# A change to a kernel

A Trainium2 kernel in raw Bass. Each change is traced through the code before it is run; then its result is given, and at the end why.

## The inputs

From the reference program:

~~~python
D_MODEL = 1024
BATCH = 1
SEQ = 1024
DEPTH = 1
DEC_BATCH = 8
DEC_SEQ = 16
PAST_LEN = 256
CHUNK = 64
N_META = 16
Q_BLOCK = 128
RWKV_HEAD_DIM = 64
RWKV_WIDTH = D_MODEL // 2
RWKV_HEADS = RWKV_WIDTH // RWKV_HEAD_DIM
DECAY_LORA = 64
AAA_LORA = 64
GATE_LORA = 128
DECAY_SCALE = 0.6065306597126334
V_HEAD = 64
MLA_WIDTH = D_MODEL - RWKV_WIDTH
MLA_HEADS = MLA_WIDTH // V_HEAD
Q_LORA = 384
KV_LORA = 256
QK_NOPE = 64
QK_ROPE = 32
ATTN_SCALE = (QK_NOPE + QK_ROPE) ** -0.5
ROPE_THETA = 10000.0
MIX_WIDTH = RWKV_WIDTH + MLA_WIDTH
C_RWKV = 3 * RWKV_WIDTH + DECAY_LORA + AAA_LORA + GATE_LORA
C_MLA = Q_LORA + KV_LORA + QK_ROPE
C_IN = C_RWKV + C_MLA
D_FF = 4 * D_MODEL
LN_EPS = 1e-5
RMS_EPS = 1e-6
GN_EPS = 64e-5
DEEPNORM_ALPHA = (2.0 * DEPTH) ** 0.25
DEEPNORM_BETA = (8.0 * DEPTH) ** -0.25
NEG_INF = -1e30
kernel_name = 'hymba_rwkv7_mla_streaming_encoder_step'
~~~

The reference program's inputs, by name, type and shape:

~~~text
x_prompt: float32 [1, 1024, 1024]
x_sample: float32 [8, 16, 1024]
cache_mla_latent: float32 [1, 8, 256, 256]
cache_mla_rope: float32 [1, 8, 256, 32]
state_rwkv: float32 [1, 8, 8, 64, 64]
state_shift: float32 [1, 8, 1, 1792]
meta_tokens: float32 [16, 1024]
ln_in_g: float32 [1024]
ln_in_b: float32 [1024]
w_in: float32 [1, 1024, 2464]
mu_shift: float32 [1, 1792]
w_decay_up: float32 [1, 64, 512]
decay_base: float32 [1, 512]
w_aaa_up: float32 [1, 64, 512]
aaa_base: float32 [1, 512]
w_gate_up: float32 [1, 128, 512]
k_k: float32 [1, 512]
k_a: float32 [1, 512]
r_k: float32 [1, 512]
gn_g: float32 [1, 512]
gn_b: float32 [1, 512]
q_norm_g: float32 [1, 384]
w_qb: float32 [1, 384, 768]
kv_norm_g: float32 [1, 256]
w_kvb: float32 [1, 256, 1024]
mla_out_g: float32 [1, 512]
w_out: float32 [1, 1024, 1024]
ln1_g: float32 [1, 1024]
ln1_b: float32 [1, 1024]
w_up: float32 [1, 1024, 4096]
w_down: float32 [1, 4096, 1024]
ln2_g: float32 [1, 1024]
ln2_b: float32 [1, 1024]
~~~

## The kernel

This version passes the check below. Parts that the changes do not touch are left out, as marked.

~~~python
from contextlib import ExitStack
import numpy as np
import concourse.bass as bass
from concourse import mybir
F32 = mybir.dt.float32
F32R = mybir.dt.float32r
I32 = mybir.dt.int32
ALU = mybir.AluOpType
ACT = mybir.ActivationFunctionType
X = mybir.AxisListType.X
P = 128
D = 1024
KD = D // P
# ... lines 14 to 20 left out
HEADS, HD = 8, 64
W = HEADS * HD
PAIRS = HEADS // 2
LORA = 64
C_RWKV = 3 * W + 2 * LORA + P
Q_LORA, KV_LORA, ROPE, NOPE = 384, 256, 32, 64
C_IN = C_RWKV + Q_LORA + KV_LORA + ROPE
QH = NOPE + ROPE
# ... lines 29 to 64 left out
def spin(pe, out, w, moving, times):
    for _ in range(times):
        pe.matmul(out, w, moving, start=True, stop=True)
# ... lines 68 to 78 left out
COLS = [P * (w - (w > META_W)) for w in range(NW)]
# ... lines 80 to 92 left out
def phase_project(nc, io, M):
    with ExitStack() as ctx:
        def sb(name, shape, dt=F32):
            return ctx.enter_context(nc.sbuf_tensor(name, shape, dt))
        S = Semaphores(nc, io["semaphores"], "a_")
# ... lines 98 to 101 left out
        ident = sb("a_ident", [P, P])
# ... lines 103 to 127 left out
        def _(sp):
# ... lines 129 to 181 left out
            sp.dma_start(ident[:, :], io["ident"]).then_inc(S("ident_landed"), 16)
# ... lines 183 to 195 left out
            for dst, src in mix_loads(io, M):
                sp.dma_start(dst, src).then_inc(S("weights_landed"), 16)
# ... lines 198 to 260 left out
        def _(dve):
            step = Steps(dve, S("dve_step"))
            def w_low(c, slot):
                dve.wait_ge(S("w_hi"), c + 1)
                dve.tensor_tensor(w_lo[slot][:, :, :], w_raw[slot][:, :, :], w_hi[slot][:, :, :].bitcast(F32),
                                  ALU.subtract).then_inc(S("w_lo"), 1)
# ... lines 267 to 279 left out
            def norm(w, t):
# ... lines 281 to 283 left out
                step(dve.scalar_tensor_tensor(h[0:n, :], h[0:n, :], mean[0:n, t, 0:1], g_row[0:n, :],
                                              ALU.subtract, ALU.mult))
                dve.scalar_tensor_tensor(h[0:n, :], h[0:n, :], rstd[0:n, t:t + 1], b_row[0:n, :], ALU.mult, ALU.add)\
                   .then_inc(S("h_ready"), 1)
            def h_low(w):
# ... lines 289 to 291 left out
                for b in range(2):
                    dve.wait_ge(S("h_hi"), 2 * w + b + 1)
                    at = hT[1][:, 4 * b:4 * b + 4, COLS[w]:COLS[w] + n]
                    dve.tensor_tensor(at, pT[2 * (w % 2) + b][:, :, 0:n],
                                      hT[0][:, 4 * b:4 * b + 4, COLS[w]:COLS[w] + n].bitcast(F32), ALU.subtract)\
# ... lines 297 to 321 left out
            for i in range(EARLY):
# ... lines 323 to 325 left out
                step(dve.tensor_tensor(past, past, p_, ALU.subtract))
                step(dve.tensor_tensor(past, past, M["mu"][0:n, :], ALU.mult))
                step(dve.tensor_tensor(p_, p_, past, ALU.add))
        @block.tensor
        def _(pe):
# ... lines 331 to 335 left out
            def turn(w):
                n = tokens(w)[1]
                pe.wait_ge(S("h_ready"), w + 1)
                for b in range(2):
                    if w >= 2:
                        wait_split(w - 2, b)
                    for k in range(4):
                        last = pe.transpose(pT[2 * (w % 2) + b][:, k, 0:n],
                                            x[w % RING][0:n, P * (4 * b + k):P * (4 * b + k + 1)], ident[0:n, 0:n])
# ... lines 345 to 352 left out
            def project(slot, half, w):
                n = tokens(w)[1]
                at = slice(COLS[w], COLS[w] + n)
                parts = [(hT[0], w_hi[half]), (hT[0], w_lo[half]), (hT[1], w_hi[half])]
                for a, (h, wt) in enumerate(parts):
                    for k in range(KD):
                        last = pe.matmul(pO[slot][0:n, 0:CH], h[:, k, at], wt[:, k, :],
# ... lines 360 to 370 left out
            pe.wait_ge(S("ident_landed"), 16)
            pe.wait_ge(S("x_landed0"), 16)
            spin(pe, pO[3][:, 0:P], ident[:, :], ident[:, :], 11)
# ... lines 374 to 389 left out
OUT_ORDER = (0, 1, 2, 3, 8, 4, 5, 6, 7)
N_TILE = len(OUT_ORDER)
# ... lines 392 to 398 left out
RAW = 4
# ... lines 400 to 411 left out
TURN_AT = {(3, 3): ("mix", 4), (4, 3): ("mix", 5), (4, 5): ("h1", 0), (4, 7): ("h1", 1), (5, 1): ("h1", 2), (5, 3): ("mix", 6),
           (5, 6): ("h1", 3), (6, 1): ("h1", 4), (6, 3): ("mix", 7), (6, 6): ("h1", 5), (7, 3): ("mix", 8), (7, 6): ("h1", 6),
           (8, 6): ("h1", 7)}
def up_order():
    order = [(0, 1), (0, 2), (1, 1), (1, 2), (0, 6), (0, 5), (0, 7), (0, 3), (0, 4)]
    for j in range(1, NJ):
        order += [(j, 6), (j, 5), (j, 7)]
        if j + 1 < NJ:
# ... lines 420 to 425 stand in the diff
        self.at = {jm: q for q, jm in enumerate(self.order)}
        self.copied, self.joined, self.squared = {}, {}, {}
        for j, m in self.order:
            if m in COPIED:
# ... lines 430 to 435 left out
        self.slot, self.after = {}, {}
# ... lines 437 to 453 left out
class DownPlan:
    def __init__(self):
# ... lines 456 to 463 left out
        for i, m in enumerate(DOWN_ORDER):
            for j in range(NJ):
# ... lines 466 to 470 left out
                elif m not in (7, 4):
# ... lines 472 to 488 left out
def phase_mlp(nc, io):
    with ExitStack() as ctx:
        U, G = UpPlan(), DownPlan()
        NQ = len(U.order)
        S = Semaphores(nc, io["semaphores"], "c_")
        ops = nc.dram_tensor("scratch_ops", (len(OPERAND), NJ, P, CUT), F32, kind="Internal").ap()
        sops = nc.dram_tensor("scratch_sample_ops", (NF, P, P), F32, kind="Internal").ap()
# ... lines 496 to 501 stand in the diff
        half, columns = stack(ctx, "hv", [P, 1]), {n: stack(ctx, f"{n}T", [P, KD]) for n in ("ln1_g", "ln1_b")}
        s_raw = [stack(ctx, f"s_raw{i}", [P, P]) for i in range(2)]
        with ExitStack() as below:
            B11, B21 = ([stack(below, f"{n}_{x}", [P, KH, SIDE_T], F32R) for x in ("hi", "lo")] for n in ("B11", "B21"))
            with ExitStack() as o:
                wo_hi, wo_lo = stack(o, "wo_hi", [P, KD, D], F32R), stack(o, "wo_lo", [P, KD, D], F32R)
                with ExitStack() as head:
                    raw = [stack(head, f"raw{i}", [P, D]) for i in range(RAW)]
                HT = {n: stack(o, f"HT{n}", [P, KH, SIDE_T]) for n in ("11", "22", "21", "12")}
                mix = [stack(o, f"mix{i}", [P, D]) for i in range(3)]
# ... lines 512 to 514 left out
                res = {i: stack(o, f"res{i}", [P, D]) for i in (1, 2)}
                stack(o, "gap", [P, 256])
                res.update({i: stack(o, f"res{i}", [P, D]) for i in (3, 0)})
                rows0 = {n: stack(o, f"{n}0", [P, D]) for n in ("ln1_g", "ln1_b")}
            with ExitStack() as u:
# ... lines 520 to 528 left out
        with ExitStack() as d:
# ... lines 530 to 533 left out
            with ExitStack() as t1:
# ... lines 535 to 546 left out
            y = [stack(d, f"y{i}", [P, D]) for i in range(N_TILE)]
            rows2 = {n: stack(d, f"{n}", [P, D]) for n in ("ln2_g", "ln2_b")}
            rows1 = {n: stack(d, f"{n}", [P, D]) for n in ("ln1_g", "ln1_b")}
        B = {1: B11, 2: B21, 3: B22, 4: T4, 5: T1, 6: T2, 7: T3}
        pS = [ctx.enter_context(nc.psum_tensor(f"c_p{i}", [P, 2, 512], F32)) for i in range(4)]
        pY, pU = [pS[i // 2][:, i % 2, :] for i in range(6)], [pS[3][:, i, :] for i in range(2)]
# ... lines 553 to 555 left out
        w_out, w_down = io["w_out"][0], io["w_down"][0]
        turns = []
        for i in range(4):
            turns += [("mix", i, u) for u in range(2)]
        for kind, i in TURN_AT.values():
            turns += [(kind, i, u) for u in range(2)]
        turns += [("h1", 8, u) for u in range(2)]
        turn_no = {key: q for q, key in enumerate(turns)}
        split_no = {key: n + 1 for n, key in enumerate(k for k in turns if k[0] == "mix")}
        copy_no = {key: n + 1 for n, key in enumerate(k for k in turns if k[0] == "h1")}
        N_COPY = len(copy_no)
        LOW_UNITS = [k for k in turns if k[0] == "h1" and k[1] <= 4]
        side_no = {key: n + 1 for n, key in enumerate(LOW_UNITS)}
        N_SIDE = len(LOW_UNITS)
        def turned(kind, i, u):
            return turn_no[kind, i, u] + 1
        def places(i):
            T = OUT_ORDER[i]
# ... lines 574 to 578 left out
        def y_rows(T):
            if T == SAMPLE_TILE:
                return io["o_y_s"].rearrange("b t d -> (b t) d")
            return io["o_y_p"][0, P * T:P * (T + 1), :]
        def h_rows(T):
# ... lines 584 to 589 stand in the diff
            j, m = U.order[q]
            first, second = up_raw[raw_of(j, 0)], up_raw[raw_of(j, 1)]
            return {1: first[:, 0:KH, :], 2: first[:, KH:KD, :], 3: first[:, KH:KD, :], 4: second[:, KH:KD, :],
                    5: w_sum[0][:, :, :], 6: w_sum[1][:, :, :], 7: second[:, 0:KH, :]}[m]
        def w_sum_no(j, m):
# ... lines 595 to 607 left out
        block = ctx.enter_context(nc.Block())
        @block.sync
        def _(sp):
            def load_mix(i):
# ... lines 612 to 622 stand in the diff
                    sp.wait_ge(S(f"h1_stored{i % RES_RING}"), 16 * (i // RES_RING))
                sp.dma_start(of(i)[:, :], h_rows(OUT_ORDER[i])).then_inc(S(f"h_landed{i % RES_RING}"), 16)
            def store_h1(i):
                sp.wait_ge(S("h1_normed"), i + 1)
                sp.dma_start(h_rows(OUT_ORDER[i]), of(i)[:, :]).then_inc(S(f"h1_stored{i % RES_RING}"), 16)
            def load_up(j, f):
                if j >= 2:
                    sp.wait_ge(S("up_lo"), U.at[j - 2, 4 if f else 3] + 1)
                sp.dma_start(up_raw[raw_of(j, f)][:, :, :], w_up[:, :, P * (NJ * f + j):P * (NJ * f + j + 1)])\
                  .then_inc(S(f"up_landed{raw_of(j, f)}"), 16)
            def store_op(j, name, src):
                sp.dma_start(ops[op_row[name], j], src).then_inc(S(f"h_stored{j % 2}"), 16)
            def part(j, c):
                return hid[j % 2][:, QUADRANT[c], 0:CUT]
# ... lines 637 to 651 stand in the diff
            load_out(6)
            load_out(7)
            load_h(1)
            load_h(2)
# ... lines 656 to 658 left out
            for i in (4, 5, 6, 7):
                load_mix(i)
# ... lines 661 to 663 left out
            load_mix(8)
# ... lines 665 to 670 left out
            sp.wait_ge(S("turned"), turned("mix", 6, 1))
# ... lines 672 to 675 left out
            sp.wait_ge(S("turned"), turned("mix", 7, 1))
            load_up(0, 1)
            store_h1(5)
            sp.wait_ge(S("turned"), turned("mix", 8, 1))
# ... lines 680 to 691 left out
            def load_down_r(m, j, src):
# ... lines 693 to 700 left out
                sp.dma_start(d_r[r % DR_RING][:, :], src).then_inc(S(f"r_landed{r % DR_RING}"), 16)
# ... lines 702 to 726 left out
            for j in range(NJ):
# ... lines 728 to 741 left out
                if j == NJ - 2:
                    sp.wait_ge(S("up_lo"), NQ)
                    sp.wait_ge(S("u_done"), U.at[NJ - 1, 2] + 1)
# ... lines 745 to 787 left out
        def _(pool):
# ... lines 789 to 797 left out
            def w_sums(j):
# ... lines 799 to 801 left out
                if j:
                    pool.wait_ge(S("up_lo"), U.at[j - 1, 5] + 1)
# ... lines 804 to 807 left out
                if j:
                    pool.wait_ge(S("up_lo"), U.at[j, 1] + 1)
                pool.tensor_tensor(w_sum[1][:, :, :], w_sum[0][:, :, :], first[:, 0:KH, :], ALU.subtract)\
                    .then_inc(S("w_summed"), 1)
                pool.tensor_tensor(second[:, 0:KH, :], first[:, 0:KH, :], second[:, 0:KH, :], ALU.subtract)\
                    .then_inc(S("w_summed"), 1)
                pool.wait_ge(S("w_summed"), 4 * j + 2)
                pool.wait_ge(S("up_lo"), U.at[j, 2] + 1)
                pool.tensor_tensor(first[:, KH:KD, :], first[:, KH:KD, :], w_sum[1][:, :, :], ALU.subtract)\
                    .then_inc(S("w_summed"), 1)
            def h_sums(j):
# ... lines 819 to 824 left out
                pool.tensor_tensor(h_sum[1][:, :], h_sum[0][:, :], c["11"], ALU.subtract).then_inc(S("h_summed"), 1)
                pool.tensor_tensor(c["12"], c["11"], c["12"], ALU.subtract).then_inc(S("h_summed"), 1)
                pool.wait_ge(S("h_summed"), 4 * j + 2)
                pool.wait_ge(S("squared"), U.squared[j, "21"])
                pool.tensor_tensor(h_sum[2][:, :], c["21"], h_sum[1][:, :], ALU.subtract).then_inc(S("h_summed"), 1)
# ... lines 830 to 835 left out
            for m in (1, 6, 7, 4):
                for j in range(NJ):
                    if m == 1:
                        pool.wait_ge(S("db_lo"), G.op_no[1, j, 1] + 1)
                        pool.tensor_tensor(t1_raw[j][:, :], down_raw(1, j, 1), t1_raw[j][:, :], ALU.subtract)\
# ... lines 841 to 844 left out
                    if m == 6:
                        pool.wait_ge(S("db_lo"), G.op_no[6, j, 0] + 1)
                        pool.wait_ge(S("t_summed"), G.summed(1, j))
                        pool.tensor_tensor(t2_raw[j][:, :], t2_raw[j][:, :], t1_raw[j][:, :], ALU.subtract)\
                            .then_inc(S("t_summed"), 1)
                    if m in (7, 4):
# ... lines 851 to 853 left out
                        pool.wait_ge(S("db_lo"), G.op_no[(5, j, 0) if m == 7 else (6, j, 2)] + 1)
                        x, t = d_r[r % DR_RING][:, :], t2_raw[j][:, :]
                        pool.tensor_tensor(t1_raw[j][:, :] if m == 7 else t, t if m == 7 else x, x if m == 7 else t, ALU.subtract)\
                            .then_inc(S("t_summed"), 1)
# ... lines 858 to 865 stand in the diff
                    if i >= 4:
                        act.wait_ge(S("out_summed"), i - 3)
                    q = turn_no["mix", i, u]
                    act.activation(zT[i % 4][0][:, KH * u:KH * u + KH, :], pU[q % 2].rearrange("p (k n) -> p k n", k=KH),
                                   ACT.Copy).then_inc(S("zT_hi"), 1)
            def h1_copies(i):
                for u in range(2):
                    act.wait_ge(S("turned"), turned("h1", i, u))
                    bank = pU[turn_no["h1", i, u] % 2].rearrange("p (k n) -> p k n", k=KH)
                    if i < 7:
                        for half, src, cols in places(i):
                            if half == 0:
                                act.activation((B11, B21)[u][0][:, :, cols], bank[:, :, src], ACT.Copy).then_inc(S("side_hi"), 1)
                        for half, src, cols in places(i):
                            last = act.activation(HT[quarter(u, half)][:, :, cols], bank[:, :, src], ACT.Copy)
                    else:
                        act.wait_ge(S("ln1_g_turned"), 16)
                        act.wait_ge(S("ln1_b_turned"), 16)
                        for k in range(KH):
                            c = slice(KH * u + k, KH * u + k + 1)
                            for half, src, cols in places(i):
                                last = act.activation(HT[quarter(u, half)][:, k, cols], bank[:, k, src], ACT.Identity,
                                                      scale=columns["ln1_g"][:, c], bias=columns["ln1_b"][:, c])
                    last.then_inc(S("h1_copied"), 1)
            def up_high(q):
# ... lines 891 to 893 left out
                elif m == 4:
# ... lines 895 to 900 left out
            def copy_out(q):
# ... lines 902 to 906 left out
                elif m == 1:
# ... lines 908 to 912 left out
            def high(dst, src, cols, done):
                act.activation(dst[0][:, :, cols], src[:, :, cols], ACT.Copy).then_inc(S(done), 1)
# ... lines 915 to 920 left out
            for kind, t in TURN_AT.values():
                if kind == "mix":
# ... lines 923 to 925 left out
                if (kind, t) == ("h1", 6):
# ... lines 927 to 932 left out
            act.wait_ge(S("h1_copied"), copy_no["h1", 7, 1])
# ... lines 934 to 953 left out
            def down_a_high(a):
# ... lines 955 to 957 left out
                elif a < DA_RING:
                    act.wait_ge(S("u_done"), U.at[NJ - 1, 2 if a < 2 else 5] + 1)
# ... lines 960 to 962 left out
            def down_b_high(m, j, x=0):
# ... lines 964 to 966 left out
                elif m == 5:
                    act.wait_ge(S("t_summed"), G.summed(1, j))
                elif m == 6 and x == 0:
                    act.wait_ge(S(f"t2_landed{j % 8}"), 16 * (j // 8 + 1))
                elif m in (7, 4) or x == 2:
# ... lines 972 to 977 left out
                else:
                    act.wait_ge(S("u_done"), U.at[NJ - 1, 2 if b < 5 else 3] + 1)
# ... lines 980 to 1008 left out
                    if m in WIDE:
                        sample_high(m, j)
        @block.vector
        def _(dve):
# ... lines 1013 to 1019 stand in the diff
                    dve.wait_ge(S("zT_hi"), split_no["mix", i, u])
                    ks = slice(KH * u, KH * u + KH)
                    dve.tensor_tensor(zT[i % 4][1][:, ks, :], pU[turn_no["mix", i, u] % 2].rearrange("p (k n) -> p k n", k=KH),
                                      zT[i % 4][0][:, ks, :].bitcast(F32), ALU.subtract).then_inc(S("zT_lo"), 1)
            def side_low(i):
                cols = places(i)[0][2]
                for u in range(2):
                    dve.wait_ge(S("side_hi"), side_no["h1", i, u])
                    dve.wait_ge(S("h1_copied"), copy_no["h1", i, u])
                    hi, lo = (B11, B21)[u]
                    dve.tensor_tensor(lo[:, :, cols], HT[quarter(u, 0)][:, :, cols], hi[:, :, cols].bitcast(F32), ALU.subtract)\
                       .then_inc(S("side_lo"), 1)
            def residual(i):
                dve.wait_ge(S(f"h_landed{i % RES_RING}"), 16 * (i // RES_RING + 1))
                dve.wait_ge(S("out_summed"), i + 1)
                for half in range(2):
                    x = of(i)[:, 512 * half:512 * half + 512]
                    dve.scalar_tensor_tensor(x, x, ALPHA, pY[2 * (i % 3) + half], ALU.mult, ALU.add).then_inc(S("h1_summed"), 1)
# ... lines 1038 to 1052 left out
            def normalise(x, t, done):
                dve.tensor_scalar(x, x, mean[:, t, 0:1], rstd[:, t:t + 1], ALU.subtract, ALU.mult).then_inc(S(done), 1)
            def finish(x, t, g, b, done):
                step(dve.scalar_tensor_tensor(x, x, mean[:, t, 0:1], g, ALU.subtract, ALU.mult))
                dve.scalar_tensor_tensor(x, x, rstd[:, t:t + 1], b, ALU.mult, ALU.add).then_inc(S(done), 1)
            def h1(i):
                dve.wait_ge(S("h1_summed"), 2 * i + 2)
                moments(of(i), i)
                scales(i, i + 1)
                spread(i)
            def spread(i):
                if i < 7:
                    dve.wait_ge(S("ln1_g_landed"), 16)
                    dve.wait_ge(S("ln1_b_landed"), 16)
                    finish(of(i)[:, :], i, rows0["ln1_g"][:, :], rows0["ln1_b"][:, :], "h1_normed")
                else:
                    normalise(of(i)[:, :], i, "h1_normed")
            def differences(i):
                cols = places(i)[-1][2]
                dve.wait_ge(S("h1_copied"), copy_no["h1", i, 1])
                dve.wait_ge(S("side_lo"), N_SIDE)
                dve.tensor_tensor(HT["11"][:, :, cols], HT["12"][:, :, cols], HT["11"][:, :, cols], ALU.subtract)\
                   .then_inc(S("T1_summed"), 1)
                dve.wait_ge(S("T1_summed"), i - 3)
                dve.tensor_tensor(HT["12"][:, :, cols], HT["22"][:, :, cols], HT["12"][:, :, cols], ALU.subtract)\
                   .then_inc(S("T3_summed"), 1)
            def up_low(q):
                dve.wait_ge(S("up_hi"), q + 1)
                hi, lo = up_op[q % A_RING]
                dve.tensor_tensor(lo[:, :, :], up_source(q), hi[:, :, :].bitcast(F32), ALU.subtract).then_inc(S("up_lo"), 1)
            def low(dst, src, cols, name, count):
                dve.wait_ge(S(f"{name}_hi"), count)
                dve.tensor_tensor(dst[1][:, :, cols], src[:, :, cols], dst[0][:, :, cols].bitcast(F32), ALU.subtract)\
                   .then_inc(S(f"{name}_lo"), 1)
            def second_sum(cols, count):
# ... lines 1088 to 1090 left out
                dve.tensor_tensor(HT["22"][:, :, cols], HT["22"][:, :, cols], HT["11"][:, :, cols], ALU.subtract)\
# ... lines 1092 to 1095 left out
            def join(q):
# ... lines 1097 to 1107 left out
                elif m == 4:
# ... lines 1109 to 1118 left out
            for i in range(3):
                dve.wait_ge(S("h1_summed"), 2 * i + 2)
                moments(of(i), i)
# ... lines 1122 to 1128 left out
            h1(3)
# ... lines 1130 to 1133 left out
            h1(4)
            side_low(2)
            residual(5)
            h1(5)
# ... lines 1138 to 1140 left out
            h1(6)
# ... lines 1142 to 1146 left out
            h1(7)
# ... lines 1148 to 1151 left out
            h1(8)
# ... lines 1153 to 1169 left out
            dve.tensor_tensor(HT["21"][:, :, :], HT["21"][:, :, :], HT["22"][:, :, :], ALU.subtract).then_inc(S("T4_summed"), 1)
            dve.wait_ge(S("T4_summed"), 1)
            low(T3, HT["12"], whole, "T3", 1)
            def down_a_low(a):
                dve.wait_ge(S("da_hi"), a + 1)
                hi, lo = d_a[G.a_slot(a)]
                dve.tensor_tensor(lo[:, :], a_raw[a % 4][:, :], hi[:, :].bitcast(F32), ALU.subtract).then_inc(S("da_lo"), 1)
            def down_b_low(m, j, x=0):
# ... lines 1178 to 1180 left out
                dve.tensor_tensor(lo[:, :], down_raw(m, j, x), hi[:, :].bitcast(F32), ALU.subtract).then_inc(S("db_lo"), 1)
            def sample_low(m, j):
# ... lines 1183 to 1185 left out
                dve.tensor_tensor(lo[:, :], s_raw[k % 2][:, :], hi[:, :].bitcast(F32), ALU.subtract).then_inc(S("s_lo"), 1)
# ... lines 1187 to 1233 left out
            def last_tile(T):
# ... lines 1235 to 1238 left out
                for n in range(2):
                    x, cols = half_of(T, n), slice(512 * n, 512 * n + 512)
                    step(dve.scalar_tensor_tensor(x, x, mean[:, T, 0:1], rows2["ln2_g"][:, cols], ALU.subtract, ALU.mult))
# ... lines 1242 to 1281 left out
            posts(len(DOWN_ORDER) - 1)
        @block.tensor
        def _(pe):
            def turn(kind, i, units=(0, 1)):
                for u in units:
# ... lines 1287 to 1301 stand in the diff
                    last.then_inc(S("turned"), 1)
            def out_rows(i, k, free=None):
                hi, lo = zT[i % 4]
                for half in range(2):
                    if free:
                        pe.wait_ge(S("h1_summed"), free + half + 1)
                    n = slice(512 * half, 512 * half + 512)
                    for a, (x, w) in enumerate(((hi, wo_hi), (hi, wo_lo), (lo, wo_hi))):
                        last = pe.matmul(pY[2 * (i % 3) + half], x[:, k, :], w[:, k, n],
# ... lines 1311 to 1313 left out
            def out_tile(i):
                pe.wait_ge(S("zT_lo"), split_no["mix", i, 1])
# ... lines 1316 to 1319 left out
            def product(q, hs=(0, 1)):
                j, m = U.order[q]
                pe.wait_ge(S("up_lo"), q + 1)
                if m in (1, 2, 5):
# ... lines 1324 to 1326 left out
                    elif q < 3:
# ... lines 1328 to 1330 left out
                elif m == 3:
# ... lines 1332 to 1334 left out
                if q < 9:
                    if m in (1, 2):
                        pe.wait_ge(S("side_lo"), N_SIDE)
                    elif m in (6, 5):
                        pe.wait_ge(S("T2_lo" if m == 6 else "T1_lo"), 1 if hs == (0,) else 2)
                    elif m in (7, 4):
# ... lines 1341 to 1344 left out
                for k in range(KH):
                    for a, (w, x) in enumerate(((hi, B[m][0]), (hi, B[m][1]), (lo, B[m][0]))):
                        for h in hs:
                            last = pe.matmul(pS[U.slot[j, m]][:, h, 0:PIECE], w[:, k, :], x[:, k, PIECE * h:PIECE * h + PIECE],
                                             start=m in (1, 2, 5) and k == 0 and a == 0, stop=k == KH - 1 and a == 2,
# ... lines 1350 to 1356 stand in the diff
                spin(pe, pY[5][:, 0:P], ident[:, :], ident[:, :], 3)
            pe.wait_ge(S("zT_lo"), split_no["mix", 2, 1])
            for k in range(KD - 2):
                pe.wait_ge(S("wo_lo"), k + 1)
                for i in range(3):
                    out_rows(i, k)
            turn("mix", 3)
            pe.wait_ge(S("wo_lo"), KD)
            for i in range(3):
# ... lines 1366 to 1373 left out
            turn("h1", 8)
# ... lines 1375 to 1403 left out
            def bank_free(i, p):
# ... lines 1405 to 1409 left out
                elif m == 2:
                    if p < 2:
                        pe.wait_ge(S("posted"), G.posted["S", 1, p])
                    elif p == 2:
                        s = U.busy_last[1]
                        pe.wait_ge(S(U.held[s][0]), U.held[s][1])
                elif m == 5:
# ... lines 1417 to 1458 left out
CHUNK = 64
HALF = -0.5 * DECAY
LEVELS = {META: 3, P: 5}
N_CONST = 6
# ... lines 1463 to 1468 left out
        self.S, self.banks, self.tag, self.number = S, banks, tag, {}
# ... lines 1470 to 1486 left out
    def wait_taken(self, eng, name):
        q = self.number[name]
        eng.wait_ge(self.S(f"{self.tag}_taken{q % len(self.banks)}"), q // len(self.banks) + 1)
ROWS_EARLY = (("k_k", W), ("k_a", W), ("r_k", W), ("gn_g", W), ("gn_b", W), ("kv_norm_g", KV_LORA), ("mla_out_g", W))
def mix_weights(sb):
    M = {
        "const": sb("m_const", [P, N_CONST, P]),
        "cvec": sb("m_cvec", [P, 8]),
        "ind": sb("m_ind", [P, 10]),
        "wdec": sb("m_wdec", [LORA + 1, W]),
        "waaa": sb("m_waaa", [LORA + 1, W]),
        "wgate": sb("m_wgate", [P, W]),
        "w_qb": sb("m_wqb", [P, Q_LORA // P, HEADS * QH]),
        "w_kvb": sb("m_wkvb", [P, 2, HEADS * 2 * HD]),
        "mu": sb("m_mu", [P, C_RWKV]),
        "ring": sb("m_ring", [P, 6, D]), "pr0": sb("m_pr0", [P, C_IN]), "pr": sb("m_pr", [P, C_IN]),
    }
    M["mixed"] = M["ring"][:, 4, :]
    for r, width in ROWS_EARLY:
        M[r] = sb(f"m_{r}", [P, width])
    return M
def mix_weights_late(sb):
    M = {n: sb(f"m_{n}", [P, W]) for n in ("a", "kt", "gate", "bonus", "gate0", "bonus0", "zr", "SA")}
# ... lines 1510 to 1515 left out
def mix_loads(io, M):
    return [
        (M["const"][:, :, :], io["const"].rearrange("m p n -> p m n")),
# ... lines 1519 to 1522 left out
        (M["w_qb"][:, :, :], io["w_qb"][0].rearrange("(k p) n -> p k n", p=P)),
        (M["w_kvb"][:, :, :], io["w_kvb"][0].rearrange("(k p) n -> p k n", p=P)),
        (M["mu"][:, :], bcast(io["mu_shift"][0])),
    ] + [(M[r][:, :], bcast(io[r][0])) for r, _ in ROWS_EARLY]
SAMPLE_AHEAD = ("shift", "norm", "lora", "turn_lora", "key_squares", "key_norm", "lora_up", "decay", "keys", "products")
# ... lines 1528 to 1530 left out
def schedule(vector=False, scalar=False):
# ... lines 1532 to 1539 left out
    ahead = lambda piece, i: [] if i > count else [(s, i, None) for s in piece if i < count or s in SAMPLE_AHEAD]
    steps = [("shift_diff", 0, None), ("squares", 0, None)] + [(s, 0, None) for piece in prepare for s in piece]
    steps += [("turn_sides", 0, None), ("turn", 0, None)]
    for i in range(count):
        beside = [[(s, i - 1, None) for s in (norm[m] if i > 1 else [])]
                  + ahead(prepare[m], i + 1) for m in range(len(prepare))]
# ... lines 1546 to 1577 left out
def phase_mix_prompt(nc, io, M):
    with ExitStack() as ctx:
        def sb(name, shape, dt=F32):
            return ctx.enter_context(nc.sbuf_tensor(name, shape, dt))
        def psum(name, shape):
            return ctx.enter_context(nc.psum_tensor(name, shape, F32))
        S = Semaphores(nc, io["semaphores"], "b_")
# ... lines 1585 to 1622 left out
        J = Jobs(S, [psum(f"b_R{i}", [P, 512]) for i in range(3)], "b")
        ident = M["const"][:, C_IDENT, :]
# ... lines 1625 to 1655 left out
        def _(pe):
# ... lines 1657 to 1663 left out
            def gram(i, jobs, n):
                m = min(n, CHUNK)
                banks = [J.fill(pe, (i, jobs, 0)), spare if jobs == "A" else J.fill(pe, (i, jobs, 1))]
                for x, (lhs, rhs) in enumerate(grams[jobs]):
                    for k in range(PAIRS):
                        for ck in range(1 if n < P else 2):
                            C = rows_of(n, ck)
                            for g in range(2):
                                r, at = slice(HD * g, HD * g + HD), CHUNK * (PAIRS * x + k)
# ... lines 1673 to 1910 left out
        def _(sp):
# ... lines 1912 to 1930 left out
            def store_mix(i):
# ... lines 1932 to 1934 left out
                sp.dma_start(io["mix"][t0 - META:t0 - META + n, :], mixed[:, :]).then_inc(S("mix_stored"), 16)
# ... lines 1936 to 1942 left out
            for i in range(NP):
# ... lines 1944 to 1957 left out
                if i == 2:
                    for dst, src in shifts:
                        sp.dma_start(dst, src).then_inc(S("shift_copied"), 16)
# ... lines 1961 to 1971 left out
        def _(pool):
            step = Steps(pool, S("pool_step"))
            for s, i, v in schedule():
# ... lines 1975 to 1978 left out
                if s == "shift_diff":
                    pool.wait_ge(S("sh_diff"), i + 1 - EARLY)
                    pool.tensor_tensor(prev[0:n, 0:C_RWKV], prev[0:n, 0:C_RWKV], M["mu"][0:n, :], ALU.mult).then_inc(S("sh_mu"), 1)
# ... lines 1982 to 2042 left out
        def _(act):
            for s, i, v in schedule(scalar=True):
# ... lines 2045 to 2056 left out
                if s == "turn_latent":
# ... lines 2058 to 2060 left out
                    src = bank[NOPE:QH, 2 * n:3 * n].unsqueeze(1).to_broadcast([ROPE, HEADS, n])
# ... lines 2062 to 2189 left out
        def _(dve):
            step = Steps(dve, S("dve_step"))
            dve.memset(laT[LORA:LORA + 1, :, :], 1.0).then_inc(S("ones_set"), 1)
            for s, i, v in schedule(vector=True):
# ... lines 2194 to 2260 left out
                if s == "latent_keys":
                    bank = J.take(dve, (i, "kn"))
                    for g in range(2):
                        src = bank[NOPE * g:NOPE * g + NOPE, 0:4 * n].rearrange("p (k n) -> p k n", k=PAIRS)
# ... lines 2265 to 2279 left out
                if s in ("grams", "grams_q"):
                    for name, dst, mask in ((("XC", XC, up_c), ("A", IA, low_c)) if s == "grams" else (("QP", QP, eq_c),)):
                        for g in range(2):
# ... lines 2283 to 2287 left out
                            if name == "A":
                                src, to = heads(bank[0:n, 0:256])[:, :, 0:m], dst[0:n, g:HEADS:2, 0:m]
                                over = mask.bitcast(I32)[0:n, 0:m].unsqueeze(1).to_broadcast([n, PAIRS, m])
                            else:
                                src = bank[0:n, :].rearrange("p (x k d) -> p x k d", x=2, k=PAIRS)[:, :, :, 0:m]
# ... lines 2293 to 2373 left out
SIDE = 2 * DEC_T
# ... lines 2375 to 2402 left out
def phase_mix_sample(nc, io, M):
    with ExitStack() as ctx:
        def sb(name, shape, dt=F32):
            return ctx.enter_context(nc.sbuf_tensor(name, shape, dt))
        def psum(name, shape):
            return ctx.enter_context(nc.psum_tensor(name, shape, F32))
        S = Semaphores(nc, io["semaphores"], "s_")
        B, T = DEC_B, DEC_T
# ... lines 2411 to 2449 left out
        J = Jobs(S, [psum(f"s_R{i}", [P, 512]) for i in range(6)], "s")
        ident = M["const"][:, C_IDENT, :]
# ... lines 2452 to 2474 left out
        def _(pe):
            def turns(name, pieces, rows=P):
                bank = J.fill(pe, name)
                for out, src in pieces(bank):
                    last = pe.transpose(out, src, ident[0:rows, 0:rows])
                J.filled(last)
            for step, v in sample_steps("tensor"):
                if step == "turn_latent":
                    bank = J.fill(pe, "cT")
                    for k in range(2):
                        pe.transpose(bank[:, k * P:k * P + P], c[:, P * k:P * k + P], ident)
                    J.filled(pe.matmul(bank[NOPE:QH, 2 * P:3 * P], kr[:, :], ident, start=True, stop=True))
                    turns("qnT", lambda b: [(b[:, k * P:k * P + P], qn[:, P * k:P * k + P]) for k in range(3)])
                if step == "queries":
                    J.wait_taken(pe, "qnT")
                    for g in range(2):
                        bank = J.fill(pe, ("q", g))
                        for k in range(3):
                            last = pe.matmul(bank[:, 0:4 * QH], qnT[:, k, :], M["w_qb"][:, k, 4 * QH * g:4 * QH * (g + 1)],
                                             start=k == 0, stop=k == 2)
                        J.filled(last)
                if step in ("turn_a", "turn_b"):
                    for name, src in (("KT", w_ex), ("khT", kt)) if step == "turn_a" else (("BT", a), ("RT", w_inc)):
                        turns(name, lambda b: [(b[:, k * P:k * P + P], src[:, P * k:P * k + P]) for k in range(4)])
# ... lines 2499 to 2512 left out
                if step in ("gram_x", "gram_q"):
# ... lines 2514 to 2520 left out
                    for x, (lhs, rhs) in enumerate(grams[name]):
                        for k in range(PAIRS):
                            for j in range(N_SIDE):
                                for g in range(2):
                                    r, at = slice(HD * g, HD * g + HD), SIDE * (PAIRS * x + k)
                                    ends[g] = pe.matmul(banks[g][quarter(j), at:at + SIDE], lhs[r, k, quarter(j)],
# ... lines 2527 to 2577 left out
                if step == "pick":
# ... lines 2579 to 2581 left out
                    for m in range(2):
                        bank = by_side(J.fill(pe, ("zy", m)))
                        for b in range(B):
                            for k in range(2):
                                for g in range(2):
                                    r, at = slice(HD * g, HD * g + HD), slice(T * b, T * b + T)
                                    last = pe.matmul(bank[r, k, :, at], state[r, 2 * m + k, b, :], KR[r, :, 2 * m + k, at],
                                                     start=True, stop=True)
                        J.filled(last)
                if step == "pick_turn":
                    for m in range(2):
                        J.wait_taken(pe, ("zy", m))
                    for x, out in enumerate((Z, Y)):
                        for k in range(PAIRS):
                            last = pe.matmul(out[:, P * k:P * k + P], zyT[:, k, x, :], ident, start=False, stop=True,
# ... lines 2597 to 2630 left out
                if step == "weights":
                    pe.wait_ge(S("p_normed"), v + 1)
                    bank = J.fill(pe, ("PT", v))
                    for k in range(2):
                        pe.transpose(bank[:, P * k:P * k + P], Pb[v % 2][:, P * k:P * k + P], ident)
                    J.filled(pe.transpose(bank[0:T, 2 * P:3 * P], Pb[v % 2][:, PAST:KEYS], ident))
                if step == "context":
# ... lines 2638 to 2640 left out
                    bank = J.fill(pe, ("ctx", v))
# ... lines 2642 to 2647 left out
                if step == "values":
                    for m in range(B):
                        J.wait_taken(pe, ("ctx", m))
# ... lines 2651 to 2658 left out
        def _(sp):
# ... lines 2660 to 2669 left out
                         io["cache_lat"][0, :, 0:P, :].rearrange("b n l -> n b l")).then_inc(S("lat_landed"), 16)
            sp.dma_start(lat[:, 1, :, :], io["cache_lat"][0, :, P:PAST, :].rearrange("b n l -> n b l"))\
              .then_inc(S("lat_landed"), 16)
            for b in range(B):
# ... lines 2674 to 2679 stand in the diff
            for b in range(B):
                sp.wait_ge(S("state_new"), b // 2 + 1)
                sp.dma_start(io["o_state_s"][b].rearrange("(g p) v -> p g v", p=P), state[:, :, b, :])\
                  .then_inc(S("stored"), 16)
            sp.wait_ge(S("rw_out"), 1)
            sp.wait_ge(S("at_out"), 1)
# ... lines 2686 to 2691 stand in the diff
            pool.wait_ge(S("yn_last"), 1)
            pool.tensor_tensor(last_z[:, :], last_z[:, :], M["gn_g"][:, :], ALU.mult).then_inc(S("yg_last"), 1)
            J.wait_taken(pool, ("q", 0))
            J.wait_taken(pool, ("q", 1))
# ... lines 2696 to 2707 left out
        def _(act):
            for s, v in sample_steps("scalar"):
# ... lines 2710 to 2764 left out
                if s == "weights":
                    bank = J.take(act, ("PT", v))
                    if v >= 2:
                        act.wait_ge(S("s_filled"), J.number[("ctx", v - 2)] + 1)
                    act.activation(PTb[v % 2][:, 0:2, :], bank[:, 0:2 * P].rearrange("p (k n) -> p k n", k=2), ACT.Copy)
                    J.taken(act.activation(PTb[v % 2][0:T, 2, :], bank[0:T, 2 * P:3 * P], ACT.Copy), ("PT", v))
                if s == "context":
                    bank = J.take(act, ("ctx", v))
                    J.taken(act.activation(ctxT[:, :, :, v, :], bank[:, 0:2 * P].rearrange("p (k h t) -> p k h t", k=2, h=HEADS),
                                           ACT.Copy), ("ctx", v))
# ... lines 2775 to 2786 left out
        def _(dve):
            step = Steps(dve, S("dve_step"))
            for s, v in sample_steps("vector"):
                if s == "mean_8":
                    step(dve.tensor_reduce(mu8, heads(last_y[:, :]), X, ALU.add))
                    step(dve.tensor_scalar(mu8, mu8, 1.0 / HD, None, ALU.mult))
                    dve.tensor_tensor(heads(last_z[:, :]), heads(last_y[:, :]), bc(mu8), ALU.subtract)\
# ... lines 2794 to 2813 left out
                if s == "turn_queries":
                    for g in range(2):
                        bank = J.take(dve, ("qT", g))
                        src = bank[NOPE:QH, :].rearrange("p (h b t) -> p h b t", h=4, b=B)
                        J.taken(dve.tensor_copy(qropeT[:, :, 4 * g:4 * g + 4, :].rearrange("p b h t -> p h b t"), src),
# ... lines 2819 to 2864 left out
                if s == "mean":
# ... lines 2866 to 2868 left out
                    dve.tensor_tensor(heads(td[:, :]), heads(Y[:, :]), bc(mu8), ALU.subtract).then_inc(S("yc_ready"), 1)
# ... lines 2870 to 2888 left out
def constants():
    at = np.arange(P)
    const, masks = np.zeros((N_CONST, P, P), np.float32), np.zeros((4, P, P), np.float32)
    same = at[:, None] // CHUNK == at[None, :] // CHUNK
    const[C_UPPER] = same & (at[:, None] < at[None, :])
    const[C_UPPER_EQ] = same & (at[:, None] <= at[None, :])
    same = at[:, None] // DEC_T == at[None, :] // DEC_T
    masks[0] = same & (at[:, None] < at[None, :])
    masks[1] = same & (at[:, None] <= at[None, :])
    row, side = at[:, None] % SIDE, np.arange(SIDE)[None, :]
# ... lines 2899 to 2902 left out
    const[C_IDENT] = np.eye(P)
    const[C_UPPER_16] = masks[0]
    own, col = at[:, None] % CHUNK, np.arange(CHUNK)[None, :]
    const[C_PAIR] = np.concatenate([col < own, own < col], 1)
    const[C_EQ_TWICE] = np.concatenate([own <= col, 2.0 * (own == col)], 1)
# ... lines 2908 to 2931 left out
def build(nc, io):
# ... lines 2933 to 2937 left out
    with ExitStack() as ctx:
        def sb(name, shape, dt=F32):
            return ctx.enter_context(nc.sbuf_tensor(name, shape, dt))
        M = mix_weights(sb)
# ... lines 2942 to 2962 left out
    io = {n: nc.dram_tensor(n, a.shape, F32, kind="ExternalInput").ap() for n, a in arrays.items()}
# ... lines 2964 to 2970 left out
~~~

## The check

Each version is built for the chip and then run in the instruction-level simulator with its race detector on. The run must end, and the outputs must be finite and agree with the reference within bounds. A version can fail by a data race, a semaphore race, a deadlock, NaN or inf, wrong values, a read of memory that it has not written, or a refusal by the build. The simulator fills memory that was never written with NaN and refuses most reads of bytes that still belong to an earlier tile. The race detector takes semaphore waits and drains, with what follows from them, as order. Queue order serves between TensorE's matmuls and transposes, except in the row-tile case below; on another engine it does not order a compute instruction's write after an earlier compute instruction's read, whatever the distance. It also counts as data races, when nothing orders them, two engines on one PSUM bank and 32-partition quadrant, reads included; two matmuls from different row tiles of one tiling mode into one bank and quadrant; and two Pool instructions in which different Q7 cores both read or both write the same 16 partitions, the cores being counted from each operand's start partition. A wait on an engine's compute instruction covers its earlier compute instructions. Most reads of SBUF or PSUM bytes last written under another tensor's name are refused, padding included.

## Change 1, to the kernel above

~~~diff
--- before.py
+++ after.py
@@ -420,6 +420,9 @@
             order += [(j + 1, 1), (j + 1, 2)]
         order += [(j, 3), (j, 4)]
     return order
+def ahead_rows(M):
+    w, mu = M["w_qb"][:, :, :].rearrange("p k n -> p (k n)"), M["mu"]
+    return {"mix0": w[:, 0:D], "mix1": w[:, D:2 * D], "wo0": mu[:, 0:D], "ident": M["const"][:, 0, :]}
 class UpPlan:
     def __init__(self):
         self.order = up_order()
@@ -496,6 +499,8 @@
         op_row = {OPERAND[m]: i for i, m in enumerate(OPERAND)}
         def stack(into, name, shape, dt=F32):
             return into.enter_context(nc.sbuf_tensor(f"c_{name}", shape, dt))
+        with ExitStack() as front:
+            ahead = ahead_rows(mix_weights(lambda name, shape: stack(front, f"ahead_{name}", shape)))
         ident = stack(ctx, "ident", [P, P])
         stats, tmp = stack(ctx, "st", [P, N_TILE, 12]), stack(ctx, "t", [P, N_TILE])
         mean, rstd = stack(ctx, "mv", [P, N_TILE, 2]), stack(ctx, "rs", [P, N_TILE])
@@ -584,6 +589,10 @@
             return io["h"][META + P * T:META + P * (T + 1), :]
         def of(i):
             return res[i % RES_RING]
+        def mix_of(i):
+            return ahead[f"mix{i}"] if i < 2 else mix[i % 3][:, :]
+        def out_raw(k):
+            return raw[k % RAW][:, :] if k else ahead["wo0"]
         def raw_of(j, f):
             return 2 * (j % 2) + f
         def up_source(q):
@@ -612,11 +621,11 @@
                 if i >= 3:
                     sp.wait_ge(S("turned"), turned("mix", i - 3, 1))
                 T = OUT_ORDER[i]
-                sp.dma_start(mix[i % 3][:, :], io["mix"][P * T:P * (T + 1), :]).then_inc(S(f"mix_landed{i % 3}"), 16)
+                sp.dma_start(mix_of(i), io["mix"][P * T:P * (T + 1), :]).then_inc(S(f"mix_landed{i % 3}"), 16)
             def load_out(k):
                 if k >= RAW:
                     sp.wait_ge(S("wo_lo"), k - RAW + 1)
-                sp.dma_start(raw[k % RAW][:, :], w_out[P * k:P * (k + 1), :]).then_inc(S(f"wo_landed{k % RAW}"), 16)
+                sp.dma_start(out_raw(k), w_out[P * k:P * (k + 1), :]).then_inc(S(f"wo_landed{k % RAW}"), 16)
             def load_h(i):
                 if i >= RES_RING:
                     sp.wait_ge(S("turned"), turned("h1", i - RES_RING, 1))
@@ -637,15 +646,9 @@
             def store_sample(j, f):
                 sp.dma_start(sops[NJ * f + j].rearrange("p (x t) -> p x t", x=2), hid[j % 2][:, 2 * f:2 * f + 2, CUT:SIDE_T])\
                   .then_inc(S(f"h_stored{j % 2}"), 16)
-            sp.dma_start(ident[:, :], io["ident"]).then_inc(S("ident_landed"), 16)
-            load_mix(0)
-            load_out(0)
-            load_out(1)
-            load_mix(1)
-            load_out(2)
             load_mix(2)
-            load_out(3)
-            load_out(4)
+            for k in range(1, 5):
+                load_out(k)
             load_mix(3)
             load_out(5)
             load_h(0)
@@ -858,8 +861,9 @@
         @block.scalar
         def _(act):
             def out_high(k):
-                act.wait_ge(S(f"wo_landed{k % RAW}"), 16 * (k // RAW + 1))
-                act.activation(wo_hi[:, k, :], raw[k % RAW][:, :], ACT.Copy).then_inc(S("wo_hi"), 1)
+                if k:
+                    act.wait_ge(S(f"wo_landed{k % RAW}"), 16 * (k // RAW + (k % RAW > 0)))
+                act.activation(wo_hi[:, k, :], out_raw(k), ACT.Copy).then_inc(S("wo_hi"), 1)
             def mix_high(i):
                 for u in range(2):
                     act.wait_ge(S("turned"), turned("mix", i, u))
@@ -1013,7 +1017,7 @@
             step = Steps(dve, S("dve_step"))
             def out_low(k):
                 dve.wait_ge(S("wo_hi"), k + 1)
-                dve.tensor_tensor(wo_lo[:, k, :], raw[k % RAW][:, :], wo_hi[:, k, :].bitcast(F32), ALU.subtract)\
+                dve.tensor_tensor(wo_lo[:, k, :], out_raw(k), wo_hi[:, k, :].bitcast(F32), ALU.subtract)\
                    .then_inc(S("wo_lo"), 1)
             def mix_low(i):
                 for u in range(2):
@@ -1287,15 +1291,15 @@
                     q = turn_no[kind, i, u]
                     if kind == "h1":
                         pe.wait_ge(S("h1_normed"), i + 1)
-                    elif u == 0:
-                        pe.wait_ge(S(f"mix_landed{i % 3}"), 16 * (i // 3 + 1))
+                    elif u == 0 and i >= 2:
+                        pe.wait_ge(S(f"mix_landed{i % 3}"), 16 * (i // 3 + (i % 3 == 2)))
                     if q >= 2:
                         before = turns[q - 2]
                         if before[0] == "mix":
                             pe.wait_ge(S("zT_lo"), split_no[before])
                         else:
                             pe.wait_ge(S("h1_copied"), copy_no[before])
-                    src = of(i) if kind == "h1" else mix[i % 3]
+                    src = of(i)[:, :] if kind == "h1" else mix_of(i)
                     for k in range(KH):
                         c = P * (KH * u + k)
                         last = pe.transpose(pU[q % 2][:, P * k:P * (k + 1)], src[:, c:c + P], ident[:, :])
@@ -1350,7 +1354,6 @@
                                              skip_group_check=True)
                 if 1 in hs:
                     last.then_inc(S("u_done"), 1)
-            pe.wait_ge(S("ident_landed"), 16)
             spin(pe, pY[5][:, 0:P], ident[:, :], ident[:, :], 4)
             for i in range(3):
                 turn("mix", i)
@@ -2674,6 +2677,14 @@
                 sp.dma_start(lat_new[:, b, :], c[T * b:T * b + T, :]).then_inc(S("latnew_landed"), 16)
             sp.dma_start(io["o_lat_s"][0].rearrange("b t l -> (b t) l"), c[:, :]).then_inc(S("stored"), 16)
             sp.dma_start(io["o_rope_s"][0].rearrange("b t r -> (b t) r"), kr[:, :]).then_inc(S("stored"), 16)
+            for g in range(2):
+                J.wait_taken(sp, ("q", g))
+            ahead = ahead_rows(M)
+            sp.dma_start(ahead["ident"], io["ident"]).then_inc(S("ahead_landed"), 16)
+            sp.dma_start(ahead["wo0"], io["w_out"][0][0:P, :]).then_inc(S("ahead_landed"), 16)
+            for i in range(2):
+                at = P * OUT_ORDER[i]
+                sp.dma_start(ahead[f"mix{i}"], io["mix"][at:at + P, :]).then_inc(S("ahead_landed"), 16)
             sp.wait_ge(S("rw_last"), 1)
             sp.wait_ge(S("at_last"), 1)
             sp.dma_start(io["mix"][SEQ - P:SEQ, :], mixed[:, :]).then_inc(S("last_stored"), 16)
@@ -2686,6 +2697,7 @@
             sp.dma_start(io["mix"][SEQ:SEQ + P, :], mixed[:, :]).then_inc(S("stored"), 16)
             sp.wait_ge(S("stored"), 16 * (3 + B))
             sp.wait_ge(S("last_stored"), 16)
+            sp.wait_ge(S("ahead_landed"), 16 * len(ahead))
         @block.gpsimd
         def _(pool):
             step = Steps(pool, S("pool_step"))
~~~

### Trace

1. Hunks in order.
- `ahead_rows(M)`: views into `w_qb` (mix0, mix1), `mu` (wo0) and `const[:, 0, :]` (ident).
- phase_mlp: opens a `front` stack, calls `mix_weights` with a maker that names tensors `c_ahead_m_...`, keeps the views and closes the stack. `c_ident` is then allocated as before.
- `mix_of`, `out_raw`: pick the ahead view for mix tiles 0 and 1 and for w_out row 0.
- `load_mix`, `load_out`: destinations go through the helpers.
- SP start of the phase: the loads of ident, mix 0, mix 1 and out 0 are removed; mix 2 and out 1 to 4 remain.
- `out_high`: no wait for k = 0, a new count on `wo_landed`. `out_low`: source through `out_raw`.
- PE `turn`: no wait for mix 0 and 1, a new count on `mix_landed`. The `ident_landed` wait is removed.
- phase_mix_sample SP: waits for jobs q0 and q1, four DMAs on `ahead_landed`, and a final wait for 64.

2. Shapes of the views. `w_qb` is [P, 3, 768], so the flattened row is 2304 floats; mix0 takes 0:1024 and mix1 1024:2048. Both fit. `mu` is C_RWKV = 1536 + 128 + 128 = 1792 floats; wo0 takes 1024. `const[:, 0, :]` is [P, 128]. All four DMA destinations are SBUF with partitions in dim 0, against DRAM sources of [128, 1024] or [128, 128]. These operands are legal.

3. Counts on `mix_landed`. Loads that remain here are i = 2..8.
- Semaphore 2: i = 2, 5, 8 wait for 16·(0+1) = 16, 32, 48.
- Semaphore 0: i = 3 waits for 16·1 = 16, i = 6 for 32.
- Semaphore 1: i = 4 waits for 16, i = 7 for 32.
Each matches its loads, since 0 and 1 no longer increment.

4. Counts on `wo_landed`, with RAW = 4. Loads are k = 1..7. Semaphore 0 sees only k = 4, whose wait is 16·(1 + 0) = 16. Semaphore 1 sees k = 1 (16) and k = 5 (32); semaphores 2 and 3 go the same way with 6 and 7. `load_out(4)` waits for `wo_lo` ≥ 1, which `out_low(0)` gives from the ahead row, so it does not depend on a removed load. No deadlock arises from these counts.

5. Sample phase, do the writes land on live bytes? `w_qb` is read by the "queries" matmuls: `J.filled(last)` follows each g, and its consumer marks `taken`. SP runs `J.wait_taken(sp, ("q", g))` for both, and a wait on the consumer follows from the filled bank, hence from the three matmuls. The mix0 and mix1 writes are ordered after those reads. Pool uses the same waits for both jobs in the printed code.

6. `const[:, 0, :]`: the sample PE reads `M["const"][:, C_IDENT, :]` in "weights" after the q jobs. Is slot 0 that matrix? If it were, SP's write would race with those transposes. The line that numbers the C_ names is left out. Copying io["ident"] into a slot would have no purpose if the slot already held the identity, so slot 0 is more plausibly another constant; this stays open. Other readers of slot 0 and of `mu` in this phase, if any, are in left-out lines too.

7. Completion of the ahead loads: `sp.wait_ge(S("ahead_landed"), 16 * len(ahead))` is 64 for four DMAs of 16. The Trainium skill's DMA page says that only the full increment means all data has landed; with all four counted there is no partial total that can meet 64. So the bytes are in SBUF when the SP block ends. Sources mix 0 and 1 are rows 0..255 of io["mix"], stored in the prompt phase, whose final store wait is left out.

8. Now the reader's side: who writes `c_ident` before its first read in phase_mlp? The removed line `sp.dma_start(ident[:, :], io["ident"])` was its printed writer. What remains is `ident = stack(ctx, "ident", [P, P])`, and the first read is `spin(pe, pY[5][:, 0:P], ident[:, :], ident[:, :], 4)`. The plan is by address: `front` allocates `const` first, is freed, and `c_ident` then starts where `c_ahead_m_const` started. Its 512 bytes per partition are the bytes of slot 0. Whether this is also the base of build's `m_const` depends on left-out lines, but the design requires it.

9. Suppose the addresses agree. Under which name were these bytes written? The sample DMA goes through `ahead_rows(M)`, where M is build's `mix_weights(sb)`, so the tensor is `m_const`. The read goes through `c_ident`, another tensor. The check says that most reads of bytes last written under another tensor's name are refused. No instruction in phase_mlp writes `c_ident` in the printed code. PE's first spin matmul therefore reads bytes that still belong to `m_const`. If the addresses did not agree, the bytes would belong to yet another tensor or be unwritten, the same kind of failure.

10. The names differ for the others too: `turn("mix", 0)` reads `ahead["mix0"]`, tensor `c_ahead_m_wqb`, last written as `m_wqb`. `out_high(0)` reads `c_ahead_m_mu`, last written as `m_mu`. ScalarE's `out_high` has no wait at k = 0. Did earlier phases rely on such a handover? Phases project, prompt and sample are handed the same M object, so there the names persist; the change is the printed place where a new handle is laid over the old bytes.

11. Overlap inside phase_mlp. The ahead views lie under later tensors. Offsets in bytes: const 3072, cvec 32, ind 40, three loras of 2048, so w_qb begins near 9288 and ends near 18504; mu begins near 26696. The B11 and B21 pairs, of about 8 to 9 KiB each, cover these. B11 and B21 are written by `h1_copies` and, in their `lo` halves, by `side_low`, behind `turned("h1", i, u)`, and the h1 transposes wait for `h1_normed`, which needs the output products of mix 0 to 2. By then mix0, mix1 and wo0 have been consumed by PE, ACT and DVE. No early overwrite shows.

12. Space: `front` is closed before the other allocations, and the same set of weights already stands in build beside the mix phases. Its total cannot be formed for what else is live, but no growth beyond it is made.

13. Weighing. The semaphore counts and the ahead waits hold. A race over `const` slot 0 is only possible, and hangs on an unseen number. The ownership fault is certain on every schedule: `c_ident` and `c_ahead_m_mu` are read without any write under those names. The forecast is a refused read at the start of phase_mlp, by PE's spin or by `out_high(0)`.

Verdict before the run: it reads memory that it has not written, or goes out of bounds (chance of passing: 6 in 100).

### Result

The version read memory that it had not written, or went out of bounds.

~~~text
RuntimeError: Attempt to read data for sbuf tensor c_ident (id: 144) accessed memory that's potentially conflicting with
  - m_const (line 2952, 
~~~

## Trying a fix

Step 9 found this fault: the refused read of `c_ident` (id: 144) meets bytes written under `m_const`. Line 2952 is likely the return of build's `sb`; the message is cut there. Step 10's `ahead` views get the same repair: reads through the `m_` handles.

~~~diff
--- before.py
+++ after.py
@@ -500,7 +500,7 @@
         def stack(into, name, shape, dt=F32):
             return into.enter_context(nc.sbuf_tensor(f"c_{name}", shape, dt))
-        with ExitStack() as front:
-            ahead = ahead_rows(mix_weights(lambda name, shape: stack(front, f"ahead_{name}", shape)))
-        ident = stack(ctx, "ident", [P, P])
+        ahead = io["ahead"]
+        stack(ctx, "ident", [P, P])
+        ident = ahead["ident"]
         stats, tmp = stack(ctx, "st", [P, N_TILE, 12]), stack(ctx, "t", [P, N_TILE])
         mean, rstd = stack(ctx, "mv", [P, N_TILE, 2]), stack(ctx, "rs", [P, N_TILE])
@@ -2952,4 +2952,5 @@
             return ctx.enter_context(nc.sbuf_tensor(name, shape, dt))
         M = mix_weights(sb)
+        io["ahead"] = ahead_rows(M)
         cleared(phase_project, M)
         M.update(mix_weights_late(sb))
~~~

The four views are now written and read under `m_const`, `m_wqb` and `m_mu`. The unused `c_ident` tensor still reserves its 512 bytes, and the other views lie below B11 and B21, which are written late. Risks are the left-out part of build, which has to hand one `io` to both phases and start both allocations at one base, and a hidden race over slot 0 or `mu`. Reads through closed handles were already in the failing version and built. Chance of passing: 77 in 100.

The patched version passed the check.

The pass confirms that reads through the `m_` handles are accepted, and with them the guess that build hands on one `io`; the chip was not tried. The patch keeps the early loads and changes the name under which the bytes are read. With equal bases, which the printed lines do not show, the instructions address the same bytes as before, so the patch then only quiets the check. The reservation where `c_ident` stood still assumes the base of `m_const`. No run tested the `ident` hunk or the other views alone.

## Why change 1 failed

The check's own rule decides: most reads of bytes last written under another tensor's name are refused, whatever their address. Before the change, `sp.dma_start(ident[:, :], io["ident"])` wrote the tensor that PE then read, behind the `ident_landed` wait.

On a chip (not run) only the checker likely objects: the overlap is at the same bytes if the offsets agree, and `sp.wait_ge(S("ahead_landed"), 16 * len(ahead))` waits for 64, the full count.

The trace in hindsight. The forecast was right; steps 8 and 9 decided it. Recounted: `w_qb` from about 9288 to about 18504, `mu` from about 26696, the `mix_landed` and `wo_landed` waits, and 64 on `ahead_landed` all hold. Step 8's equal base rested on left-out lines; the message confirms an overlap with `m_const`, not that the bases are equal. Step 6's question about slot 0 stayed open; the patched version keeps that DMA and its waits, and the check found no race there. Step 11's "about 8 to 9 KiB each" rested on an unprinted `SIDE_T`. Step 10's further reads, of `c_ahead_m_wqb` and `c_ahead_m_mu`, are not shown to be refused by the failing run; the patched version no longer has these tensors, since it reads build's own.

To carry over. When bytes are read through a tensor that overlaps another one, for example after a load is moved into an earlier phase, check under which tensor's name the bytes were last written; equal addresses do not satisfy this check.
